# A change to a kernel

A Trainium2 kernel in raw Bass. Each change is traced through the code before it is run; then its result is given, and at the end why.

## The inputs

From the reference program:

~~~python
D_MODEL = 2048
BATCH = 1
SEQ = 256
DEPTH = 1
DEC_BATCH = 8
DEC_SEQ = 8
PAST_LEN = 2048
PAGE_SIZE = 128
LRU_WIDTH = D_MODEL // 2
LRU_BLOCKS = 16
LRU_BLOCK = LRU_WIDTH // LRU_BLOCKS
LRU_C = 8.0
CONV_WIDTH = 4
DN_HEAD_DIM = 128
DN_HEADS = (D_MODEL // 2) // DN_HEAD_DIM
DN_DK = DN_HEAD_DIM
DN_DV = DN_HEAD_DIM
DN_QK = DN_HEADS * DN_DK
DN_VW = DN_HEADS * DN_DV
DN_CHUNK = 64
POOL_WIDTH = D_MODEL // 2
POOL_WINDOWS = (2, 4, 8, 16)
POOL_GROUPS = 4
POOL_GROUP = POOL_WIDTH // POOL_GROUPS
POOL_BUF = 15
D_FF = 4 * D_MODEL
EPS = 1e-6
IN_SPLITS = (LRU_WIDTH, LRU_WIDTH, DN_QK, DN_QK, DN_VW, DN_VW, DN_HEADS, DN_HEADS, POOL_WIDTH, D_MODEL, D_MODEL, D_MODEL)
D_IN = sum(IN_SPLITS)
kernel_name = 'hybrid_rglru_deltanet_pool_step'
~~~

The reference program's inputs, by name, type and shape:

~~~text
x_prompt: float32 [1, 256, 2048]
x_sample: float32 [8, 8, 2048]
state_lru_h: float32 [1, 8, 1024]
state_lru_conv: float32 [1, 8, 3, 1024]
state_dn_s: float32 [1, 8, 8, 128, 128]
state_dn_conv: float32 [1, 8, 3, 3072]
state_pool: float32 [1, 8, 15, 1024]
norm_mix: float32 [1, 2048]
w_in: float32 [1, 2048, 13328]
lru_conv_w: float32 [1, 4, 1024]
lru_conv_b: float32 [1, 1024]
lru_gate_a_w: float32 [1, 16, 64, 64]
lru_gate_a_b: float32 [1, 1024]
lru_gate_x_w: float32 [1, 16, 64, 64]
lru_gate_x_b: float32 [1, 1024]
lru_lambda: float32 [1, 1024]
dn_conv_w: float32 [1, 4, 3072]
dn_a_log: float32 [1, 8]
dn_dt_bias: float32 [1, 8]
dn_norm_w: float32 [1, 128]
pool_w: float32 [1, 4, 256, 256]
pool_scale: float32 [1, 1024]
w_br_lru: float32 [1, 1024, 2048]
w_br_dn: float32 [1, 1024, 2048]
w_br_pool: float32 [1, 1024, 2048]
w_out: float32 [1, 2048, 2048]
norm_mlp: float32 [1, 2048]
w_up: float32 [1, 2048, 8192]
w_down: float32 [1, 8192, 2048]
norm_final: float32 [2048]
~~~

## The kernel

This version passes the check below. Parts that the changes do not touch are left out, as marked.

~~~python
from contextlib import ExitStack
import numpy as np
import concourse.bass as bass
from concourse import mybir
ALU = mybir.AluOpType
ACT = mybir.ActivationFunctionType
F32 = mybir.dt.float32
F32R = mybir.dt.float32r
P = 128
D = 2048
NP, DB, DT = 256, 8, 8
NS = DB * DT
N = NP + NS
W = D // 2
FF = 4 * D
KD, KW = D // P, W // P
HEADS = W // P
# ... lines 18 to 27 left out
C_MIX, C_MLP, C_FIN, C_CW = 0, KD, 2 * KD, 3 * KD
# ... lines 29 to 36 left out
QKV_N, QKV_T = 2, 0
LRU_N, LRU_T = QKV_N + 6 * 8, QKV_T + 6 * 4
GPL_N, GPL_T = LRU_N + 4 * 8, LRU_T + 4 * 4
POOL_N, POOL_T = GPL_N + 4 * 12, GPL_T + 4 * 8
GPP_N, GPP_T = POOL_N + 16, POOL_T + 8
# ... lines 42 to 48 left out
    def link(self, ins):
        ins.then_inc(self.sem, 1)
        self.n += 1
        if self.loop is None:
            self.eng.wait_ge(self.sem, self.n)
        else:
            it, start, first, per = self.loop
            self.eng.wait_ge(self.sem, it * per + (self.n - first * per))
# ... lines 57 to 63 left out
def cols(t, index, width, lo=0, n=None, rows=P):
    n = width if n is None else n
    if isinstance(index, int):
        return t[0:rows, index * width + lo:index * width + lo + n]
    return t[0:rows, bass.ds(index * width + lo, n)]
def build(nc, A):
    with ExitStack() as ctx:
        place = [(nc.sbuf_base + 31) // 32 * 32]
        def sb(name, n, dt=F32):
            t = nc.alloc_sbuf_tensor_at(name, [P, n], dt, offset=place[0])
            place[0] += (4 * n + 31) // 32 * 32
            return t
        at_raw = place[0]
        RAW, HI = sb("raw", RING * TILE), sb("hi", RING * TILE, F32R)
        LO = nc.alloc_sbuf_tensor_at("lo", [P, RING * TILE], F32R, offset=at_raw)
        XH, XL = sb("x_hi", KD * N, F32R), sb("x_lo", KD * N, F32R)
        OH, OL = sb("o_hi", KW * N, F32R), sb("o_lo", KW * N, F32R)
        MG = sb("merged", KD * N)
        at_qkv = place[0]
        QKV = sb("qkv", 24 * N)
        SCR = sb("scratch", 24 * N)
# ... lines 85 to 89 left out
        V0 = 16 * N
        PRM = sb("params", NPAR)
        R = sb("rms_scale", N)
        GS = sb("gate", 2 * N)
        RN, BG = sb("qk_scale_rows", N), sb("beta_gamma_rows", N)
        RS, SELS = sb("rows_split", 2 * N, F32R), sb("row_pickers", 2 * P, F32R)
        COL = sb("token_columns", 3 * 56)
        MASKI = sb("mask_incl", N)
        LM = sb("level_masks", 6 * P)
        M1T = sb("mask_first_t", P)
# ... lines 100 to 105 stand in the diff
        RC = sb("pool_recip", GROUPS * 16)
# ... lines 107 to 112 stand in the diff
        CV, TR, TI, TH, G2, GL, AA = (scr(2336 + 2 * N * i, 2 * N) for i in range(7))
        GWT = scr(2336 + 14 * N, 4 * P)
        SEG = scr(2336 + 14 * N + 4 * P, N, 16)
        ROW = [SCR[0:16, 2976 + N * i:2976 + N * (i + 1)] for i in (0, 1, 2, 3, 6, 7, 8, 9, 10, 11)]
        SQ8, SQA = MG[:, 0:8 * N], MG[:, 0:2 * N]
        GQ = (G2, G2, G2, MG[:, 14 * N:16 * N])
        HR = nc.alloc_sbuf_tensor_at("head_rows", [P, 2 * N], F32R, offset=at_qkv + 4 * 24 * N)
        RM = [HR[:, 0:N], HR[:, N:2 * N]]
# ... lines 121 to 129 stand in the diff
        SS = scr(o + 14 * P, DB * P)
        assert o + 22 * P == 24 * N
        UP = scr(0, 910)
        SA, SB_ = scr(910, 910), scr(1820, 910)
        DD = scr(2730, 2 * N)
        PW = scr(3370, GROUPS * 2 * GW_)
        PI, PO = scr(5418, KW * DB * PB), scr(6378, KW * (DB + 1) * PB)
        ZT, O1 = scr(0, 2 * N), scr(2 * N, 2 * N)
        RO = scr(4 * N, N, 16)
        ZR = nc.alloc_sbuf_tensor_at("z_rows", [P, 2 * N], F32R, offset=at_qkv + 4 * 29 * N)
        ZRM = [ZR[:, 0:N], ZR[:, N:2 * N]]
        OSQ = scr(7 * N, 8 * N)
        OV, OT = scr(7 * N, N, 16), scr(8 * N, N, 16)
        RT = [scr(15 * N, N), scr(16 * N, N)]
# ... lines 144 to 148 left out
        AX = [ctx.enter_context(nc.psum_tensor(f"aux{i}", [P, 512], F32)) for i in range(4)]
# ... lines 150 to 154 left out
        (const_loaded, conv_in_loaded, ones_ready, masks_ready, xhi_ready, xlo_ready, sq_used, var_ready, sqrt_ready) = map(sem, (
# ... lines 156 to 159 left out
        prefix_ready, tail_copied, conv_ready, th_ready, qkv_ready = map(sem, (
            "prefix_ready", "tail_copied", "conv_ready", "th_ready", "qkv_ready"))
        (row_a, row_b, row_c, row_d, row_e, row_f, row_g, row_psum, row_cols, row_beg, qk_sq) = map(sem, (
# ... lines 163 to 171 left out
        (rm_ready, bc_psum, dt_ready, dt_exp, dtm_ready, qg_ready, khat_ready, vt_ready, tok_psum, tok_scaled,
         lt_ready, xt_psum, x_ready, y_psum, y_ready, z_psum, uw_psum, w0_ready, s1_psum, s1_ready, ws_ready,
         w1_psum, w_ready, fin_psum, dn_done, ss_loaded, ss_stored) = map(sem, (
# ... lines 175 to 188 left out
        out_stored, y_stored = sem("out_stored"), sem("y_stored")
# ... lines 190 to 192 left out
        def _(sp):
# ... lines 194 to 196 left out
            def load(n0, per, it, j, w, row, col):
# ... lines 198 to 201 left out
                rows = w[row:row + 512] if isinstance(row, int) else w[bass.ds(row, 512)]
# ... lines 203 to 207 left out
            def qkv(it):
                for j in range(8):
                    load(QKV_N, 8, it, j, A["w_in"], j % 4 * 512, it * 512 + (Q0 + j // 4 * 256))
            def lru(it):
                for j in range(8):
                    load(LRU_N, 8, it, j, A["w_in"], j % 4 * 512, it * 256 + (XL0, GL0)[j // 4])
# ... lines 214 to 266 left out
        def _(pool):
            ch = Chain(pool, pool_step)
# ... lines 269 to 275 left out
            pool.memset(ident[:], 0.0)
            pool.memset(MASKI[:], 1.0)
            pool.memset(LM[:], 1.0)
            pool.memset(M1T[:], 1.0)
            pool.memset(BM[:], 1.0)
# ... lines 281 to 286 stand in the diff
                pool.memset(RC[:, 16 * g:16 * (g + 1)], 1.0 / (2 << g))
            ch.link(pool.memset(F16[:], 0.0))
            pool.memset(EONE[:, 15:16], 1.0)
            ch.link(pool.memset(SELS[0:8, 0:P].bitcast(F32), 1.0))
            ch.link(pool.memset(SELS[32:40, 0:P].bitcast(F32), 1.0))
# ... lines 292 to 321 left out
            pool.dma_start(CI, A["conv_in"]).then_inc(conv_in_loaded, 16)
            pool.dma_start(GWT, A["gates"][:, 0:4 * P]).then_inc(gw_loaded, 16)
# ... lines 324 to 330 left out
                level_mask(level)
            select(M1T[:], [[-2, P // 2], [0, 2]], 0, 1)
# ... lines 333 to 338 stand in the diff
                                         ALU.mult, ALU.add)
                ch.link(ins)
                ins = pool.tensor_tensor(ID2[r:r + 16, :], ident[r:r + 16, r:r + 8], ident[r:r + 16, r + 8:r + 16],
                                         ALU.add)
                if r == 0:
                    ch.link(ins)
# ... lines 345 to 347 left out
            def history(strip, strips_done, ct, evac):
                if strips_done is not None:
                    pool.wait_ge(conv_ready, strips_done)
                    pool.wait_ge(tail_copied, strips_done)
# ... lines 352 to 357 left out
                for m in range(2):
                    pool.tensor_copy(cols(CO, ct, 27, 27 * m, 3), PAD[m][:, NP:NP + 3])
                    ins = pool.tensor_copy(
                        cols(CO, ct, 27, 27 * m + 3, 24).rearrange("p (b t) -> p b t", b=DB),
                        PAD[m][:, NP + 3:347].rearrange("p (b t) -> p b t", b=DB)[:, :, DT:DT + 3])
                ins.then_inc(tail_copied, 1)
            history(0, None, 0, 2 + BANKS)
            with pool.Fori(1, 12) as s:
                history(s, s, s * 2, s * 2 + (2 + BANKS))
# ... lines 367 to 374 stand in the diff
                    ins = pool.tensor_copy(cols(LHO, it, 18, 9 * m + 1, 8),
                                           TR[:, m * N + NP + DT - 1:(m + 1) * N:DT])
                ins.then_inc(lho_copied, 1)
            def gate_weights(it):
                pool.wait_ge(gates_psum, it)
                pool.dma_start(GWT, cols(A["gates"], it, 4 * P)).then_inc(gw_loaded, 16)
            lru(0)
# ... lines 382 to 390 stand in the diff
                for i in range(2):
                    ins = pool.tensor_scalar(RM[i], RS[:, i * N:(i + 1) * N].bitcast(F32), ID2[:, h:h + 1],
                                             None, ALU.mult)
                return ins
            def head(h, following):
                pool.dma_start(SS.rearrange("p (b v) -> p b v", b=DB), A["s_in"][:, h].rearrange("b k v -> k b v")) \
                    .then_inc(ss_loaded, 16)
                pool.wait_ge(dt_exp, h + 1)
# ... lines 399 to 405 stand in the diff
                pool.dma_start(A["s_out"][:, h].rearrange("b k v -> k b v"),
                               SS.rearrange("p (b v) -> p b v", b=DB)).then_inc(ss_stored, 16)
                pool.dma_start(A["p_out"][h], S1).then_inc(ss_stored, 16)
                pool.wait_ge(ss_stored, h * 32 + 32)
            def clear_rows():
                for t in (XT, LT, XX, YY, QKD):
                    pool.memset(t[NS:P, NP:N], 0.0)
# ... lines 413 to 427 stand in the diff
            pool.dma_start(PW, A["pool_w"]).then_inc(pool_loaded, 16)
            ups = UP.rearrange("p (m c) -> p m c", m=2)
            ch.link(pool.memset(ups[:, :, 0:PB], 0.0))
            pool.wait_ge(pool_loaded, 32)
            samples = [ups[:, m, PB + NP:455].rearrange("p (b t) -> p b t", b=DB) for m in range(2)]
            for g in range(GROUPS):
# ... lines 434 to 443 left out
                for m in range(2):
                    c = 2 * g + m
                    pool.tensor_copy(PO[:, c * 135:c * 135 + PB], ups[:, m, NP:NP + PB])
                    ins = pool.tensor_copy(
                        PO[:, c * 135 + PB:(c + 1) * 135].rearrange("p (b t) -> p b t", b=DB),
                        samples[m][:, :, DT:DT + PB])
                ins.then_inc(ptail_copied, 1)
            pool.wait_ge(ptail_copied, GROUPS)
            pool.dma_start(A["pool_out"], PO).then_inc(out_stored, 16)
# ... lines 453 to 458 stand in the diff
                if s:
                    pool.wait_ge(zb_psum, s)
# ... lines 461 to 465 left out
            pool.dma_start(X2, A["x"]).then_inc(x2_loaded, 16)
# ... lines 467 to 493 left out
        def qkv_steps(rms, silu, rows):
            steps = {0: [rms], 1: [lambda: silu(0)], 4: [lambda: silu(1)]}
            for s in range(2, 11):
# ... lines 497 to 502 stand in the diff
        def dn_place(k, peeled):
            if peeled:
# ... lines 505 to 509 left out
        def dn_steps(step, h, late):
            steps = {}
# ... lines 512 to 517 left out
        def _(act):
            ch = Chain(act, act_step)
            act.dma_start(PRM[:], A["params"]).then_inc(const_loaded, 16)
            act.dma_start(LH0[:], A["lru_h0"]).then_inc(const_loaded, 16)
            def split(n0, per, it, j):
# ... lines 523 to 526 left out
                act.activation(HI[:, slot * TILE:(slot + 1) * TILE], RAW[:, slot * TILE:(slot + 1) * TILE],
                               ACT.Copy).then_inc(hi_ready, 1)
            def root(n, rows=P):
                act.wait_ge(var_ready, n)
                act.activation(*n_root[n - 1], ACT.Sqrt).then_inc(sqrt_ready, 1)
# ... lines 532 to 534 left out
            for g in range(4):
# ... lines 536 to 538 left out
                for k in range(4 * g, 4 * g + 4):
                    if k % 2 == 0:
                        act.wait_ge(x_loaded[k // 2], 16)
                    act.activation(XH[:, k * N:(k + 1) * N], MG[:, k * N:(k + 1) * N], ACT.Copy,
                                   scale=PRM[:, C_MIX + k:C_MIX + k + 1]).then_inc(xhi_ready, 1)
                split(0, 8, 0, 2 * g + 1)
                for i in (2 * g, 2 * g + 1):
                    act.activation(QKV[:, 2 * i * N:2 * (i + 1) * N], MG[:, 2 * i * N:2 * (i + 1) * N],
                                   ACT.Square).then_inc(sqx_ready, 1)
            def silu(strip):
                act.wait_ge(conv_ready, strip + 1)
                act.activation(TH, CV, ACT.Tanh).then_inc(th_ready, 1)
            def row_scalars(part):
                if part == 1:
                    act.wait_ge(row_c, 1)
                    act.activation(ROW[6], ROW[4], ACT.Ln)
                    act.activation(F16[:, 24:32], F16[:, 16:24], ACT.Ln).then_inc(row_d, 1)
                    return
                if part in (4, 5, 6):
                    return
                if part == 2:
                    act.wait_ge(row_e, 1)
                    act.activation(ROW[8], ROW[7], ACT.Exp, scale=-1.0).then_inc(row_f, 1)
                    return
                if part == 3:
                    act.wait_ge(row_cols, 1)
                    for c, n in enumerate((P, P, NS)):
                        ins = act.activation(COL[0:n, c * 56 + 48:c * 56 + 56], COL[0:n, c * 56 + 8:c * 56 + 16],
                                             ACT.Exp)
                    ins.then_inc(row_beg, 1)
                    return
                act.wait_ge(row_a, 1)
                act.activation(ROW[2], ROW[0], ACT.Tanh, scale=0.5)
# ... lines 572 to 580 stand in the diff
                    act.activation(GS[:, 0:1], ones[:, 0:1], ACT.Sqrt)
                    steps[n][0]()
                if n + 1 < 40:
# ... lines 584 to 598 stand in the diff
                    for m in range(2):
                        act.activation(TR[:, m * N:(m + 1) * N], AX[2 * m][:, 0:N], ACT.Tanh, scale=0.5,
                                       bias=cols(PRM, it, 2, C_GA + m, 1))
                        ins = act.activation(TI[:, m * N:(m + 1) * N], AX[2 * m + 1][:, 0:N], ACT.Tanh, scale=0.5,
                                             bias=cols(PRM, it, 2, C_GX + m, 1))
                    ins.then_inc(gate_tanh, 1)
                elif k == 1:
# ... lines 606 to 608 left out
                    act.activation(G2, AA, ACT.Square).then_inc(a_ready, 1)
                elif k == 2:
                    act.wait_ge(m_ready, it + 1)
                    act.activation(TR, TH, ACT.Sqrt, scale=-1.0).then_inc(root_ready, 1)
                elif k == 3:
                    act.wait_ge(evacuated, it * 4 + (LRU_T + 4 + BANKS))
                    act.activation(GQ[it], GL, ACT.Square).then_inc(gsq_ready, 1)
                elif k == 4:
                    act.wait_ge(gin_ready, it + 1)
                    act.activation(GQ[it], GQ[it], ACT.Tanh, scale=0.7978845608028654).then_inc(gth_ready, 1)
                elif k == 5:
                    act.wait_ge(of_ready, it + 1)
                    act.activation(cols(OH, it, 2 * N), GL, ACT.Copy).then_inc(ohi_ready, 1)
# ... lines 622 to 630 stand in the diff
                act.wait_ge(evacuated, it * 8 + (t0 + 4 * s + 2 + BANKS))
                act.activation(GS[:], GS[:], ACT.Tanh, scale=0.5).then_inc(gate_ready, 1)
            def dn_step(h, k):
                if k == 0:
                    act.wait_ge(bc_psum, h + 1)
                    act.wait_ge(dt_ready, h + 1)
                    act.activation(DTM, DTM, ACT.Exp).then_inc(dt_exp, 1)
                    act.activation(EG, AX[2][:, 0:N], ACT.Exp)
                    act.activation(VT, cols(QKV, h, N, V0), ACT.Copy).then_inc(vt_ready, 1)
                elif k == 1:
                    act.wait_ge(tok_psum, h + 1)
                    for c, n in enumerate((P, P, NS)):
                        act.activation(VB[0:n, c * P:(c + 1) * P], AX[2][0:n, c * P:(c + 1) * P], ACT.Copy,
                                       scale=cols(COL, h, 1, c * 56 + 16, 1, n))
                    for c, n in enumerate((P, P, NS)):
                        act.activation(KBG[0:n, c * P:(c + 1) * P], AX[3][0:n, c * P:(c + 1) * P], ACT.Copy,
                                       scale=cols(COL, h, 1, c * 56 + 48, 1, n))
                    for c, n in enumerate((P, P, NS)):
                        ins = act.activation(KDC[0:n, c * P:(c + 1) * P], AX[3][0:n, c * P:(c + 1) * P], ACT.Copy,
                                             scale=cols(COL, h, 1, c * 56 + 40, 1, n))
                    ins.then_inc(tok_scaled, 1)
                elif k == 15:
                    act.wait_ge(uw_psum, h + 1)
# ... lines 654 to 660 stand in the diff
            def gated(it, n0, t0, h0, after):
                if it == 0:
                    own = {8: [lambda: gate(0, 0, t0, 0)], 10: [lambda: dn_step(h0, 0)], 11: [lambda: dn_step(h0, 1)]}
                else:
                    own = joined({8: [lambda: gate(it, 0, t0, 0)]}, dn_steps(dn_step, it + h0, False))
# ... lines 666 to 673 left out
            def pool_hi(g):
                act.wait_ge(of_ready, 4 + g + 1)
                act.activation(OH[:, 2 * g * N:2 * (g + 1) * N], DD, ACT.Copy).then_inc(ohi_ready, 1)
# ... lines 677 to 680 left out
            def o_squares():
                act.wait_ge(dn_done, HEADS)
                act.activation(OSQ, QKV[:, V0:V0 + 8 * N], ACT.Square).then_inc(osq_ready, 1)
            def z_gate(s):
                act.wait_ge(evacuated, Z_T + 2 * s + 2 + BANKS)
                act.activation(ZT, GS[:], ACT.Tanh, scale=0.5).then_inc(zr_tanh, 1)
                act.wait_ge(of_ready, 8 + s + 1)
                act.activation(OH[:, 2 * s * N:2 * (s + 1) * N], O1, ACT.Copy).then_inc(ohi_ready, 1)
            walk(split, Z_N, 16, 0, 16, {**late(3, GPP_T, 4), 4: [o_squares], 6: [lambda: root(3)],
                                         8: [lambda: z_gate(0)], 12: [lambda: z_gate(1)], 16: [lambda: z_gate(2)]})
            def merged_hi(strip):
                act.wait_ge(merged_ready, strip + 1)
# ... lines 693 to 702 left out
            def residual(s):
# ... lines 704 to 706 left out
                act.activation(GS[:], cols(X2, s, 2 * N), ACT.Square).then_inc(sq2_ready, 1)
                for m in range(2):
                    ins = act.activation(cols(XH, s, 2 * N, m * N, N), cols(X2, s, 2 * N, m * N, N), ACT.Copy,
                                         scale=cols(PRM, s, 2, C_MLP + m, 1))
# ... lines 711 to 716 left out
            def relu2(it, s):
# ... lines 718 to 721 left out
                act.activation(OH[:, 2 * s * N:2 * (s + 1) * N], HF, ACT.Copy).then_inc(hf_ready, 1)
# ... lines 723 to 725 left out
            def last_squares(d):
                act.wait_ge(evacuated, 7 * 24 + MLP_T + 8 + 2 * d + 2 + BANKS)
                act.wait_ge(sq2_used, 8 + d)
                act.activation(GS[:], X2[:, 2 * d * N:2 * (d + 1) * N], ACT.Square).then_inc(sq2_ready, 1)
                if d < 6:
                    for c in (2 * d, 2 * d + 1):
                        ins = act.activation(MG[:, c * N:(c + 1) * N], X2[:, c * N:(c + 1) * N], ACT.Copy,
                                             scale=PRM[:, C_FIN + c:C_FIN + c + 1])
# ... lines 734 to 749 left out
        def _(dve):
            ch = Chain(dve, dve_step)
            link = ch.link
            dve.sem_inc(lo_ready, RING)
            dve.sem_inc(evacuated, BANKS)
            def tt(out, a, b, op):
                return dve.tensor_tensor(out, a, b, op)
# ... lines 757 to 759 left out
            def stt(out, a, s, b, op0, op1):
                return dve.scalar_tensor_tensor(out=out, in0=a, scalar=s, in1=b, op0=op0, op1=op1)
            def split(n0, per, it, j):
                slot = (n0 + it * per + j) % RING
                dve.wait_ge(hi_ready, it * per + (n0 + j + 1))
                t = slice(slot * TILE, (slot + 1) * TILE)
# ... lines 766 to 773 stand in the diff
                link(tt(t2, t1, t1, ALU.mult))
                link(tt(t2, t2, t0, ALU.mult))
                link(ts(t2, t2, -0.5, ALU.mult, 1.5, ALU.add))
                ins = tt(out, t1, t2, ALU.mult)
                if rows_scale is not None:
                    link(ins)
                    ins = ts(out, out, rows_scale, ALU.mult)
                return ins
# ... lines 782 to 785 left out
            for g in range(4):
                split(0, 8, 0, 2 * g)
                for k in range(4 * g, 4 * g + 4):
                    dve.wait_ge(xhi_ready, k + 1)
                    c = slice(k * N, (k + 1) * N)
                    stt(XL[:, c], MG[:, c], PRM[:, C_MIX + k:C_MIX + k + 1], XH[:, c].bitcast(F32),
                        ALU.mult, ALU.subtract).then_inc(xlo_ready, 1)
# ... lines 793 to 797 left out
            tt(QKV[:, 0:N], QKV[:, 0:N], QKV[:, N:2 * N], ALU.add).then_inc(sqx_sum, 1)
            def rms_first():
                dve.wait_ge(sq_used, 1)
# ... lines 801 to 810 left out
            def conv(n0, per, it, j, t, tval, strip, first, ct, bias):
                tile_done(n0, per, it, j)
                if not first:
                    dve.wait_ge(tail_copied, strip)
# ... lines 815 to 818 left out
                dve.wait_ge(prefix_ready, strip + 1)
# ... lines 820 to 834 left out
            def silu(strip):
                if strip < 2:
                    last = (0, 8, 0, 6 + strip)
                else:
                    last = (QKV_N, 8, strip // 2, 4 * (strip % 2) + 3)
                conv(*last, 2 * strip, QKV_T + 2 * strip + 2 + BANKS, strip, strip == 0, 2 * strip, None)
                dve.wait_ge(th_ready, strip + 1)
                stt(cols(QKV, strip, 2 * N), TH, 1.0, CV, ALU.add, ALU.mult).then_inc(qkv_ready, 1)
            def rows_split(i, rows):
                c = slice(i * N, (i + 1) * N)
                link(dve.tensor_copy(RS[0:16, c], rows[0:16, :]))
                link(tt(RS[32:48, c], rows[0:16, :], RS[0:16, c].bitcast(F32), ALU.subtract))
            def row_scalars(part):
# ... lines 848 to 856 left out
                elif part == 1:
# ... lines 858 to 860 left out
                    dve.sem_inc(row_c, 1)
# ... lines 862 to 867 left out
                elif part == 2:
# ... lines 869 to 878 left out
                    dve.sem_inc(row_e, 1)
# ... lines 880 to 884 left out
                elif part == 5:
# ... lines 886 to 894 left out
                    dve.sem_inc(row_g, 1)
                elif part == 3:
# ... lines 897 to 899 left out
                    link(dve.tensor_copy(COL[0:NS, 112:160], AX[0][0:NS, 96:144]))
                    dve.sem_inc(row_cols, 1)
                    dve.wait_ge(row_beg, 1)
                    for c, n in enumerate((P, P, NS)):
# ... lines 904 to 921 stand in the diff
            def lru_step(it, k):
                if k == 0:
                    dve.wait_ge(gate_tanh, it + 1)
                    for m in range(2):
                        c = slice(m * N, (m + 1) * N)
# ... lines 927 to 929 left out
                elif k == 1:
                    dve.wait_ge(a_ready, it + 1)
                    stt(TH, G2, 1.0, TH, ALU.add, ALU.mult).then_inc(m_ready, 1)
                elif k == 2:
# ... lines 934 to 948 left out
                    ins.then_inc(h_ready, 1)
# ... lines 950 to 957 left out
                elif k == 5:
                    dve.wait_ge(gth_ready, it + 1)
                    link(stt(GL, GQ[it], 1.0, GL, ALU.add, ALU.mult))
                elif k == 6:
                    dve.wait_ge(h_ready, it + 1)
                    stt(GL, TR, 0.5, GL, ALU.mult, ALU.mult).then_inc(of_ready, 1)
# ... lines 964 to 972 stand in the diff
                tile_done(n0, 12, it, 6 * s + 3)
                dve.wait_ge(evacuated, it * 8 + (t0 + 4 * s + BANKS))
                for m in range(2):
                    tt(GS[:, m * N:(m + 1) * N], MB[m][:, 0:N], R[:], ALU.mult).then_inc(evacuated, 1)
            def merge(n0, t0, g0, it, s, branch):
# ... lines 978 to 985 left out
                dve.wait_ge(evacuated, it * 8 + (t0 + 4 * s + 4 + BANKS))
# ... lines 987 to 997 left out
            def dn_step(h, k):
                if k == 0:
# ... lines 1000 to 1006 left out
                    tt(KB, KT, AX[3][:, 0:N], ALU.mult).then_inc(khat_ready, 1)
                elif k == 1:
# ... lines 1009 to 1020 left out
                    tt(XT[0:NS, NP:N], ident[0:NS, 0:NS], YY[0:NS, NP:N], ALU.subtract).then_inc(lt_ready, 1)
                    for n, c, _ in both:
                        tt(QKD[0:n, c], AX[1][0:n, c], DTM[0:n, c], ALU.mult)
                elif k == 2:
                    dve.wait_ge(xt_psum, h + 1)
                    dve.tensor_copy(XX[:, 0:NP], AX[0][:, 0:NP])
                    dve.tensor_copy(XX[0:NS, NP:N], AX[0][0:NS, NP:N]).then_inc(x_ready, 1)
# ... lines 1028 to 1046 left out
                elif k == 16:
                    dve.wait_ge(s1_psum, h + 1)
                    dve.wait_ge(s1_ready, h + 1)
                    dve.tensor_copy(WS, AX[2][:, 2 * P:3 * P]).then_inc(ws_ready, 1)
                elif k == 17:
                    dve.wait_ge(w1_psum, h + 1)
                    tt(U12[:, 0:P], U12[:, 0:P], AX[1][:, P:2 * P], ALU.add)
                    link(tt(U12[0:NS, P:2 * P], U12[0:NS, P:2 * P], AX[1][0:NS, 2 * P:3 * P], ALU.add))
                    tt(WX.rearrange("p (b v) -> p b v", b=4), U12[0:NS, None, P:2 * P].to_broadcast([NS, 4, P]),
# ... lines 1056 to 1063 stand in the diff
                        c = slice(b * P, (b + 1) * P)
                        ins = stt(SS[:, c], SS[:, c], EG[:, t:t + 1], AX[b // 4][:, b % 4 * P:(b % 4 + 1) * P],
                                  ALU.mult, ALU.add)
                    ins.then_inc(dn_done, 1)
            def gated(it, n0, t0, g0, h0, branch, after):
# ... lines 1069 to 1076 left out
            def late(it, n0, t0, g0, h0, branch):
# ... lines 1078 to 1082 left out
                steps = {2: [gate1], 4: [merge1]}
# ... lines 1084 to 1126 left out
            steps = late(3, GPL_N, GPL_T, 0, 0, 0)
            steps[8] = [lambda: pool_sums(0)]
            for g in (1, 2):
                steps[8 + 4 * g] = [lambda g=g: pool_out(g - 1), lambda g=g: pool_sums(g)]
            walk(split, POOL_N, 16, 0, 16, steps)
            gated(0, GPP_N, GPP_T, 8, 4, 1, {4: [lambda: pool_out(2), lambda: pool_sums(3)], 6: [lambda: pool_out(3)]})
            for it in range(1, 4):
# ... lines 1134 to 1140 stand in the diff
                tile_done(Z_N, 16, 0, 4 * s + 3)
                for m in range(2):
                    tt(GS[:, m * N:(m + 1) * N], MB[2 * (s % 2) + m][:, 0:N], R[:], ALU.mult).then_inc(evacuated, 1)
# ... lines 1144 to 1150 left out
                stt(O1, O1, PRM[:, C_DNW:C_DNW + 1], ZT, ALU.mult, ALU.mult).then_inc(of_ready, 1)
# ... lines 1152 to 1154 left out
            steps = late(3, GPP_N, GPP_T, 8, 4, 1)
# ... lines 1156 to 1159 left out
            dve.wait_ge(ss_stored, HEADS * 32)
# ... lines 1161 to 1223 left out
            dve.sem_inc(tok_var, 1)
# ... lines 1225 to 1241 left out
        def _(pe):
            pe.sem_inc(tile_used, RING)
# ... lines 1244 to 1247 left out
            def tile(n0, per, t0, tper, it, j, t, kb, blocks, xh, xl, wait=None, between=(), half=None):
# ... lines 1249 to 1252 left out
                for m in range(2):
                    if kb == 0:
                        pe.wait_ge(evacuated, it * tper + (t0 + t + m + 1))
# ... lines 1256 to 1263 left out
                    if half is not None and m == 0:
                        ins.then_inc(half, 1)
# ... lines 1266 to 1269 left out
            def first_tile(j):
                g, s = j // 2, j % 2
                pe.wait_ge(lo_ready, j + 1 + RING)
                for k in range(4 * g, 4 * g + 4):
                    pe.wait_ge(xlo_ready, k + 1)
# ... lines 1275 to 1280 left out
            def x_sum():
                pe.wait_ge(sqx_sum, 1)
                pe.wait_ge(ones_ready, 1)
                pe.matmul(AX[0][:, 0:N], ones[:], QKV[:, 0:N], start=True, stop=True).then_inc(sq_used, 1)
# ... lines 1285 to 1302 left out
            def strip(n0, per, t0, tper, it, j, t, xh, xl, waits=None, tiles=4, between=None):
                for i in range(tiles):
                    tile(n0, per, t0, tper, it, j + i, t, 4 * i, 4 * tiles, xh, xl,
                         None if waits is None else waits(i), (between or {}).get(j + i, ()))
            def turn_rows():
                pe.wait_ge(row_g, 1)
                for c, (n, lo, hi) in enumerate(((P, 0, P), (P, P, 2 * P), (NS, NP, N))):
                    for i, row in enumerate((ROW[9], ROW[2], ROW[8])):
# ... lines 1311 to 1329 stand in the diff
                if isinstance(it, int) and it == 0:
                    pe.wait_ge(row_beg, 2)
                for m in range(2):
                    for g in range(2):
                        ins = pe.matmul(AX[2 * m + g][:, 0:N], GWT[:, (2 * m + g) * P:(2 * m + g + 1) * P],
                                        CV[:, m * N:(m + 1) * N], start=True, stop=True)
                ins.then_inc(gates_psum, 1)
# ... lines 1337 to 1345 stand in the diff
                def mm(out, a, b):
                    return pe.matmul(out, a, b, start=True, stop=True)
                if k == 0:
# ... lines 1349 to 1357 left out
                    mm(AX[3][:, 0:N], lo, RM[1]).then_inc(bc_psum, 1)
# ... lines 1359 to 1368 left out
                elif k == 2:
# ... lines 1370 to 1372 left out
                    mm(AX[0][0:NS, NP:N], XT[:, NP:N], ident[:, 0:NS]).then_inc(xt_psum, 1)
# ... lines 1374 to 1389 left out
                elif k == 15:
# ... lines 1391 to 1393 left out
                    for c in (1, 2):
                        n, lo, hi = units[c]
                        ins = mm(AX[1][:, lo:hi], KBG[:, c * P:(c + 1) * P], XT[:, lo:hi])
                    ins.then_inc(uw_psum, 1)
                elif k == 16:
                    pe.wait_ge(w0_ready, h + 1)
# ... lines 1400 to 1420 stand in the diff
                    ins.then_inc(fin_psum, 1)
            def gated(it, n0, t0, h0, first, o0, between=None):
                between = dict(between or {})
                if h0 is not None:
                    for h in (h0, it + h0) if it == 1 else (it + h0,):
# ... lines 1426 to 1451 left out
            for g in range(GROUPS):
                strip(POOL_N, 16, POOL_T, 8, 0, 4 * g, 2 * g, XH, XL,
                      between={7: [(7, lambda: pool_product(0))], 11: [(7, lambda: pool_product(1))],
# ... lines 1455 to 1457 left out
                gated(it, GPP_N, GPP_T, 4, None, 4)
            def o_sums():
# ... lines 1460 to 1467 stand in the diff
                if s:
                    pe.wait_ge(o_ready, 8 + s)
# ... lines 1470 to 1472 left out
            for s in range(4):
                strip(Z_N, 16, Z_T, 8, 0, 4 * s, 2 * s, XH, XL,
                      between={1: [(7, o_sums)], 5: [(7, lambda: z_rows(0))], 9: [(7, lambda: z_rows(1))],
# ... lines 1476 to 1489 left out
            def mlp(it, between):
# ... lines 1491 to 1493 left out
                for j in range(16):
                    d, half = j // 4 * 2 + j % 2, j // 2 % 2
                    tile(MLP_N, 32, MLP_T, 24, it, 16 + j, 8 + 2 * d, 4 * half, 8, OH, OL,
                         (hm_ready, it * 4 + 2 * (half + 1)) if j in (0, 2) else None,
                         half=last_half if it == 7 and j == 15 else None)
# ... lines 1499 to 1517 left out
def kernel(x_prompt, x_sample, state_lru_h, state_lru_conv, state_dn_s, state_dn_conv, state_pool,
# ... lines 1519 to 1533 left out
    gates = np.zeros((P, KW, 2, P), np.float32)
# ... lines 1535 to 1550 left out
    A = {k: nc.dram_tensor("in_" + k, t.shape, F32, kind="ExternalInput").ap() for k, t in inputs.items()}
    A.update({k: nc.dram_tensor("out_" + k, s, F32, kind="ExternalOutput").ap() for k, s in outputs.items()})
    build(nc, A)
    r = run_bass_kernel_spmd(nc, [{"in_" + k: t for k, t in inputs.items()}], core_ids=[0]).results[0]
    rows = lambda k, n: r["out_" + k].reshape(P, -1, n).transpose(2, 1, 0).reshape(n, -1)
    y, conv, lru, pooled = rows("y", N), rows("conv_out", 27), rows("lru_out", 9), rows("pool_out", 135)
# ... lines 1557 to 1563 left out
~~~

## The check

Each version is built for the chip and then run in the instruction-level simulator with its race detector on. The run must end, and the outputs must be finite and agree with the reference within bounds. A version can fail by a data race, a semaphore race, a deadlock, NaN or inf, wrong values, a read of memory that it has not written, or a refusal by the build. The simulator fills memory that was never written with NaN and refuses most reads of bytes that still belong to an earlier tile.

## Change 1, to the kernel above

~~~diff
--- before.py
+++ after.py
@@ -100,6 +100,7 @@
         ident, ones = sb("ident", P), sb("ones", P)
         EONE = sb("one_column", 32)
         ID2 = sb("ident_pairs", 8)
+        SELW = sb("sample_tokens", P)
         BM = sb("batch_mask", DB)
         LH0, LHO = sb("lru_h0", KW * DB), sb("lru_h_out", KW * (DB + 1))
         NSP = sb("lru_rate", KW)
@@ -107,6 +108,8 @@
         F16 = sb("pool_first", 32)
         SMALL = sb("small", 4)
         assert place[0] <= nc.sbuf_usable_end, place[0]
+        def samples_of(t, lo):
+            return t.rearrange("p (b x) -> p b x", b=DB)[:, :, lo:lo + DT]
         def scr(lo, n, rows=P):
             return SCR[0:rows, lo:lo + n]
         CI, CO, PAD = scr(0, CT * 24), scr(768, CT * 27), [scr(1632, 347), scr(1984, 347)]
@@ -121,9 +124,9 @@
         WX = scr(2 * N, 4 * P, NS)
         VT, XX, YY = scr(2 * N, N), scr(3 * N, N), scr(4 * N, N)
         o = 5 * N + 64
-        XT, KT, QT, KB, EG, COMB, DTM, LT, QKD = (
+        XT, KT, QT, KB, EG, WK1, QG1, WQS, DTM, LT, QKD = (
             scr(o, N), scr(o + N, N), scr(o + 2 * N, N), scr(o + 3 * N, N), scr(o + 4 * N, N),
-            scr(o + 5 * N, 2 * N), scr(o + 7 * N, N), scr(o + 8 * N, N), scr(o + 9 * N, N))
+            scr(o + 5 * N, P), scr(o + 5 * N + P, P), scr(o + 5 * N + 2 * P, 32 * DB), scr(o + 7 * N, N), scr(o + 8 * N, N), scr(o + 9 * N, N))
         o += 10 * N
         VB, KBG, KDC = scr(o, 3 * P), scr(o + 3 * P, 3 * P), scr(o + 6 * P, 3 * P)
         W0, U12, S1, WS = scr(o + 9 * P, P), scr(o + 10 * P, 2 * P), scr(o + 12 * P, P), scr(o + 13 * P, P)
@@ -281,6 +284,7 @@
             pool.memset(RS[:].bitcast(F32), 0.0)
             pool.memset(SELS[:].bitcast(F32), 0.0)
             pool.memset(ID2[:], 0.0)
+            pool.memset(SELW[:], 0.0)
             pool.memset(SEG, 1.0)
             pool.memset(SMALL[:, 0:2], 1.0)
             for g in range(GROUPS):
@@ -333,6 +337,8 @@
             select(M1T[:], [[2, P // 2], [0, 2]], 0, -1)
             select(M1T[:], [[0, P // 2], [1, 2]], -1, 0)
             ch.link(pool.tensor_scalar(SMALL[:, 2:3], SMALL[:, 1:2], -1.0, 1.0, ALU.mult, ALU.add))
+            ch.link(pool.tensor_copy(SELW[:, 0:NS].rearrange("p (b t) -> p b t", b=DB),
+                                     ident.rearrange("p (b x) -> p b x", b=DB)[:, :, 0:DT]))
             ch.link(pool.tensor_tensor(BM[0:NS, 0:4], BM[0:NS, 0:4], BM[0:NS, 4:8], ALU.add))
             for r in (0, 32):
                 ins = pool.tensor_scalar(SELS[r:r + 16, P:2 * P], SELS[r:r + 16, 0:P].bitcast(F32), -1.0, 1.0,
@@ -367,8 +373,7 @@
             def lru(it):
                 history(it + 12, it + 12, it * 2 + 24, it * 4 + (LRU_T + 2 + BANKS))
                 if it == 3:
-                    pool.wait_ge(tail_copied, 16)
-                    pool.dma_start(A["conv_out"], CO).then_inc(out_stored, 16)
+                    return
                 pool.wait_ge(h_ready, it + 1)
                 for m in range(2):
                     pool.tensor_copy(cols(LHO, it, 18, 9 * m, 1), TR[:, m * N + NP - 1:m * N + NP])
@@ -382,9 +387,8 @@
             for it in range(1, 4):
                 gate_weights(it)
                 lru(it)
-            pool.wait_ge(out_stored, 16)
-            pool.wait_ge(lho_copied, 4)
-            pool.dma_start(A["lru_out"], LHO[:]).then_inc(out_stored, 16)
+            pool.wait_ge(tail_copied, 16)
+            pool.dma_start(A["conv_out"], CO).then_inc(out_stored, 16)
             def rows(h):
                 if h:
                     pool.wait_ge(bc_psum, h)
@@ -399,7 +403,9 @@
                 pool.tensor_tensor(DTM, DTM, MASKI[:], ALU.mult).then_inc(dtm_ready, 1)
                 pool.wait_ge(khat_ready, h + 1)
                 pool.wait_ge(vt_ready, h + 1)
-                pool.tensor_tensor(COMB[:, N:2 * N], QT, EG, ALU.mult).then_inc(qg_ready, 1)
+                pool.tensor_tensor(QG1, QT[:, P:2 * P], EG[:, P:2 * P], ALU.mult)
+                pool.tensor_tensor(samples_of(WQS, DT), samples_of(QT[:, NP:N], 0), samples_of(EG[:, NP:N], 0),
+                                   ALU.mult).then_inc(qg_ready, 1)
                 if following:
                     rows(h + 1).then_inc(rm_ready, 1)
                 pool.wait_ge(dn_done, h + 1)
@@ -413,15 +419,22 @@
                 for t in (VB, KBG):
                     pool.memset(t[NS:P, 2 * P:3 * P], 0.0)
                 ch.link(pool.memset(U12[NS:P, P:2 * P], 0.0))
-            def half(h0):
+            def clear_decay():
                 ch.link(pool.memset(DTM, 0.0))
                 pool.sem_inc(rm_ready, 1)
+            def half(h0):
+                ch.link(pool.memset(WQS, 0.0))
                 clear_rows()
                 for h in range(h0, h0 + 3):
                     head(h, True)
                 head(h0 + 3, False)
             pool.wait_ge(row_beg, 2)
             rows(0)
+            pool.wait_ge(h_ready, 4)
+            clear_decay()
+            pool.wait_ge(lho_copied, 4)
+            pool.dma_start(A["lru_out"], LHO[:]).then_inc(out_stored, 16)
+            pool.wait_ge(out_stored, 32)
             pool.wait_ge(o_ready, 4)
             half(0)
             pool.dma_start(PI, A["pool_in"]).then_inc(pool_loaded, 16)
@@ -453,6 +466,7 @@
             pool.wait_ge(out_stored, 48)
             pool.wait_ge(o_ready, 8)
             rows(4)
+            clear_decay()
             half(4)
             pool.wait_ge(ro_ready, 1)
             for s in range(4):
@@ -497,6 +511,7 @@
                 steps[4 * s - 1] = [lambda s=s: silu(s)]
             for i, part in enumerate((0, 1, 6, 2, 4, 5)):
                 steps[10 + 4 * i] = [lambda part=part: rows(part)]
+            steps[38] = [lambda: rows(3)]
             return steps
         def down_tile(d):
             return 16 + d // 2 * 4 + 2 + d % 2
@@ -572,9 +587,21 @@
                 act.activation(ROW[3], ROW[1], ACT.Exp).then_inc(row_b, 1)
                 act.activation(NSP[:], F16[:, 8:16], ACT.Exp)
                 act.activation(SMALL[:, 3:4], PRM[:, C_ALOG:C_ALOG + 1], ACT.Exp).then_inc(row_b, 1)
+            def qk_squares(i):
+                if i == 0:
+                    act.wait_ge(qkv_ready, 8)
+                    act.wait_ge(xlo_ready, KD)
+                for r in range(4 * i, 4 * i + 4):
+                    if r >= 8:
+                        act.wait_ge(sq_used, 1 + r - 7)
+                    act.activation(SQ8[:, r % 8 * N:(r % 8 + 1) * N], QKV[:, r * N:(r + 1) * N],
+                                   ACT.Square).then_inc(qk_sq, 1)
             for j in range(2):
                 split(BA_N, 2, 0, j)
             steps = qkv_steps(lambda: root(1), silu, row_scalars)
+            for i, n in enumerate((28, 29, 30, 32)):
+                steps.setdefault(n, []).append(lambda i=i: qk_squares(i))
+            steps[37] = [lambda: root(2)]
             split(QKV_N, 8, 1, 0)
             for n in range(40):
                 if n == 0:
@@ -584,15 +611,6 @@
                     split(QKV_N, 8, 1 + (n + 1) // 8, (n + 1) % 8)
                 for step in steps.get(n, ()) if n else ():
                     step()
-            def qk_squares(i):
-                if i == 0:
-                    act.wait_ge(qkv_ready, 8)
-                    act.wait_ge(xlo_ready, KD)
-                for r in range(4 * i, 4 * i + 4):
-                    if r >= 8:
-                        act.wait_ge(sq_used, 1 + r - 7)
-                    act.activation(SQ8[:, r % 8 * N:(r % 8 + 1) * N], QKV[:, r * N:(r + 1) * N],
-                                   ACT.Square).then_inc(qk_sq, 1)
             def lru_step(it, k):
                 if k == 0:
                     act.wait_ge(gates_psum, it + 1)
@@ -622,9 +640,7 @@
                     act.wait_ge(lho_copied, it + 1)
             def lru(it, after):
                 walk_ahead(split, LRU_N, 8, it, 8, after)
-            lru(0, {**{i + 1: [lambda i=i: qk_squares(i)] for i in range(3)},
-                    4: [lambda: silu(11), lambda: qk_squares(3)],
-                    6: [lambda: row_scalars(3)], 7: [lambda: root(2)]})
+            lru(0, {4: [lambda: silu(11)]})
             for it in range(1, 4):
                 lru(it, lru_steps(lru_step, it - 1))
             def gate(it, s, t0, g0):
@@ -654,7 +670,8 @@
                     act.activation(W0, AX[0][:, 0:P], ACT.Copy)
                     act.activation(U12[:, 0:P], AX[0][:, P:2 * P], ACT.Copy)
                     act.activation(U12[0:NS, P:2 * P], AX[0][0:NS, 2 * P:3 * P], ACT.Copy)
-                    act.activation(COMB[:, P:N], AX[1][:, P:N], ACT.Copy, scale=-1.0).then_inc(w0_ready, 1)
+                    act.activation(samples_of(WQS, 0), samples_of(AX[1][:, NP:N], 0), ACT.Copy, scale=-1.0)
+                    act.activation(WK1, AX[1][:, P:2 * P], ACT.Copy, scale=-1.0).then_inc(w0_ready, 1)
                 elif k == 16:
                     act.wait_ge(s1_psum, h + 1)
                     act.activation(S1, AX[2][:, 0:P], ACT.Copy).then_inc(s1_ready, 1)
@@ -766,8 +783,10 @@
                 tt(LO[:, t], RAW[:, t], HI[:, t].bitcast(F32), ALU.subtract).then_inc(lo_ready, 1)
             def tile_done(n0, per, it, j):
                 dve.wait_ge(tile_used, it * per + (n0 + j + 1 + RING))
-            def rsqrt(n, ss, t0, t1, t2, out, inv_n, rows_scale=None):
+            def rsqrt(n, ss, t0, t1, t2, out, inv_n, rows_scale=None, more=()):
                 link(ts(t0, ss, inv_n, ALU.mult, EPS, ALU.add))
+                for part in more:
+                    link(stt(t0, part, inv_n, t0, ALU.mult, ALU.add))
                 dve.sem_inc(var_ready, 1)
                 dve.wait_ge(sqrt_ready, n)
                 link(dve.reciprocal(t1, t1))
@@ -904,18 +923,20 @@
                         b = c * 56
                         ins = tt(COL[0:n, b + 48:b + 56], COL[0:n, b + 48:b + 56], COL[0:n, b + 16:b + 24], ALU.mult)
                     link(ins)
+            def row_norms():
+                dve.wait_ge(sq_used, 1 + 16)
+                link(rsqrt(2, AX[1][0:16, 0:N], ROW[4], ROW[5], ROW[6], RN[0:16, :], 1.0, SMALL[0:16, 0:1],
+                           [AX[1][32 * j:32 * j + 16, 0:N] for j in (1, 2, 3)]))
+                rows_split(0, RN)
+                dve.sem_inc(row_beg, 1)
             for j in range(2):
                 split(BA_N, 2, 0, j)
             steps = qkv_steps(rms_first, silu, row_scalars)
+            steps[37] = [row_norms]
             for n in range(40):
                 split(QKV_N, 8, 1 + n // 8, n % 8)
                 for step in steps.get(n, ()):
                     step()
-            def row_norms():
-                dve.wait_ge(sq_used, 1 + 16)
-                link(rsqrt(2, AX[1][0:16, 0:N], ROW[4], ROW[5], ROW[6], RN[0:16, :], 1.0, SMALL[0:16, 0:1]))
-                rows_split(0, RN)
-                dve.sem_inc(row_beg, 1)
             def lru_conv(it):
                 conv(LRU_N, 8, it, 3, 0, it * 4 + (LRU_T + 2 + BANKS), it + 12, False, it * 2 + 24,
                      [cols(PRM, it, 2, C_CB + m, 1) for m in range(2)])
@@ -964,9 +985,15 @@
                 else:
                     dve.wait_ge(ohi_ready, it + 1)
                     tt(cols(OL, it, 2 * N), GL, cols(OH, it, 2 * N).bitcast(F32), ALU.subtract).then_inc(o_ready, 1)
+                    if it < 3:
+                        return
+                    for m in range(2):
+                        dve.tensor_copy(cols(LHO, it, 18, 9 * m, 1), TR[:, m * N + NP - 1:m * N + NP])
+                        ins = dve.tensor_copy(cols(LHO, it, 18, 9 * m + 1, 8), TR[:, m * N + NP + DT - 1:(m + 1) * N:DT])
+                    ins.then_inc(lho_copied, 1)
             def lru(it, after):
                 walk(split, LRU_N, 8, it, 8, {**after, 8: [lambda: lru_conv(it)]})
-            lru(0, {4: [lambda: silu(11)], 6: [lambda: row_scalars(3)], 7: [row_norms]})
+            lru(0, {4: [lambda: silu(11)]})
             for it in range(1, 4):
                 lru(it, lru_steps(lru_step, it - 1))
             def gate(n0, t0, it, s):
@@ -1056,8 +1083,7 @@
                        BM[0:NS, 0:4, None].to_broadcast([NS, 4, P]), ALU.mult).then_inc(w_ready, 1)
                 elif k == 18:
                     dve.wait_ge(fin_psum, h + 1)
-                    dve.tensor_copy(cols(QKV, h, N, V0, NP), AX[3][:, 0:NP])
-                    tt(cols(QKV, h, N, V0 + NP, NS), AX[3][:, NP:N], WS[:, NS:2 * NS], ALU.add)
+                    dve.tensor_copy(cols(QKV, h, N, V0), AX[3][:, 0:N])
                     stt(S1, S1, EG[:, NP - 1:NP], AX[2][:, 0:P], ALU.mult, ALU.add)
                     for b in range(DB):
                         t = NP + DT * b + DT - 1
@@ -1134,7 +1160,8 @@
                 gated(it, GPP_N, GPP_T, 8, 4, 1, late(it - 1, GPP_N, GPP_T, 8, 4, 1))
             def o_norm():
                 dve.wait_ge(o_ss_psum, 1)
-                link(rsqrt(3, AX[2][0:16, 0:N], OV, OT, RT[0][0:16], RO, 1.0 / P))
+                link(rsqrt(3, AX[2][0:16, 0:N], OV, OT, RT[0][0:16], RO, 1.0 / P,
+                      more=[AX[2][32 * j:32 * j + 16, 0:N] for j in (1, 2, 3)]))
                 rows_split(0, RO)
                 dve.sem_inc(ro_ready, 1)
             def z_out(s):
@@ -1311,19 +1338,23 @@
                         ins = pe.transpose(AX[0][0:n, c * 48 + i * 16:c * 48 + (i + 1) * 16], row[:, lo:hi],
                                            ident[0:16, 0:16])
                 ins.then_inc(row_psum, 1)
-            def qkv(it):
+            def qkv(it, between):
                 for s in range(2):
-                    strip(QKV_N, 8, QKV_T, 4, it, 4 * s, 2 * s, XH, XL)
-            for it in range(1, 6):
-                qkv(it)
+                    strip(QKV_N, 8, QKV_T, 4, it, 4 * s, 2 * s, XH, XL, between=between)
             def qk_sums(i):
                 if i == 0:
                     pe.wait_ge(qkv_ready, 8)
                     pe.wait_ge(masks_ready, 1)
-                for r in range(4 * i, 4 * i + 4):
-                    pe.wait_ge(qk_sq, r + 1)
-                    pe.matmul(AX[1][0:16, 0:N], EONE[:, 15 - r:31 - r], SQ8[:, r % 8 * N:(r % 8 + 1) * N],
-                              start=r == 0, stop=r == 15).then_inc(sq_used, 1)
+                pe.wait_ge(qk_sq, 4 * i + 4)
+                for j in range(4):
+                    r = 4 * i + j
+                    ins = pe.matmul(AX[1][32 * j:32 * j + 16, 0:N], EONE[:, 15 - r:31 - r],
+                                    SQ8[:, r % 8 * N:(r % 8 + 1) * N], start=i == 0, stop=i == 3)
+                ins.then_inc(sq_used, 4)
+            for it in range(1, 4):
+                qkv(it, {})
+            qkv(4, {5: [(7, lambda: qk_sums(0))], 6: [(7, lambda: qk_sums(1))], 7: [(7, lambda: qk_sums(2))]})
+            qkv(5, {1: [(7, lambda: qk_sums(3))], 2: [(7, turn_rows)]})
             def gates(it):
                 pe.wait_ge(gw_loaded, it * 16 + 16)
                 pe.wait_ge(conv_ready, it + 13)
@@ -1337,9 +1368,7 @@
             def lru(it, between):
                 strip(LRU_N, 8, LRU_T, 4, it, 0, 0, XH, XL, between=between)
                 strip(LRU_N, 8, LRU_T, 4, it, 4, 2, XH, XL, between=between)
-            lru(0, {0: [(7, lambda: qk_sums(0))], 1: [(7, lambda: qk_sums(1)), (7, turn_rows)], 2: [(7, lambda: qk_sums(2))],
-                    3: [(7, lambda: qk_sums(3))], 7: [(7, lambda: gates(0))]})
-            for it in range(1, 4):
+            for it in range(4):
                 lru(it, {7: [(7, lambda: gates(it))]})
             units = ((P, 0, P), (P, P, 2 * P), (NS, NP, N))
             def dn_step(h, k, first):
@@ -1400,21 +1429,24 @@
                     pe.wait_ge(qg_ready, h + 1)
                     pe.wait_ge(ss_loaded, h * 16 + 16)
                     mm(AX[3][:, 0:P], W0, QKD[:, 0:P])
-                    for b in range(DB):
-                        c = slice(NP + DT * b, NP + DT * (b + 1))
-                        mm(AX[2][:, 2 * P:3 * P].rearrange("p (a t) -> p a t", a=2)[:, :, DT * b:DT * (b + 1)],
-                           SS[:, b * P:(b + 1) * P], COMB.rearrange("p (a t) -> p a t", a=2)[:, :, c])
+                    for r in range(2):
+                        for j in range(4):
+                            b = 2 * j + r
+                            pe.matmul(AX[2][32 * j:32 * (j + 1), 2 * P:3 * P], WQS[:, 32 * b - 16 * r:32 * b - 16 * r + 32],
+                                      SS[:, b * P:(b + 1) * P], start=r == 0, stop=r == 1)
                     mm(AX[2][:, 0:P], KDC[:, 0:P], W0).then_inc(s1_psum, 1)
                 elif k == 17:
                     pe.wait_ge(s1_ready, h + 1)
                     pe.wait_ge(ws_ready, h + 1)
-                    mm(AX[1][:, P:2 * P], COMB[:, P:2 * P], S1)
-                    pe.transpose(AX[1][0:NS, 2 * P:3 * P], WS[:, 0:NS], ident[:]).then_inc(w1_psum, 1)
+                    mm(AX[1][:, P:2 * P], WK1, S1)
+                    mm(AX[1][:, 2 * P:3 * P], SELW[:], WS).then_inc(w1_psum, 1)
                 elif k == 18:
                     pe.wait_ge(w_ready, h + 1)
-                    pe.matmul(AX[3][:, P:2 * P], S1, COMB[:, N + P:N + 2 * P], start=True, stop=False)
+                    pe.matmul(AX[3][:, P:2 * P], S1, QG1, start=True, stop=False)
                     pe.matmul(AX[3][:, P:2 * P], U12[:, 0:P], QKD[:, P:2 * P], start=False, stop=True)
-                    mm(AX[3][:, NP:N], U12[:, P:2 * P], QKD[:, NP:N])
+                    pe.matmul(AX[3][:, NP:N], U12[:, P:2 * P], QKD[:, NP:N], start=True, stop=False)
+                    pe.matmul(AX[3][:, NP:N], WS, ident.rearrange("p (b x) -> p b x", b=DB)[:, :, DT:2 * DT],
+                              start=False, stop=True)
                     mm(AX[2][:, 0:P], KDC[:, P:2 * P], U12[:, 0:P])
                     for i in range(2):
                         ins = mm(AX[i][:, 0:512], KDC[32 * i:32 * (i + 1), 2 * P:3 * P], WX[32 * i:32 * (i + 1), :])
@@ -1460,8 +1492,9 @@
                 pe.wait_ge(osq_ready, 1)
                 pe.wait_ge(dn_done, HEADS)
                 for h in range(HEADS):
-                    ins = pe.matmul(AX[2][0:16, 0:N], EONE[:, 15 - h:31 - h], OSQ[:, h * N:(h + 1) * N],
-                                    start=h == 0, stop=h == HEADS - 1)
+                    j = h % 4
+                    ins = pe.matmul(AX[2][32 * j:32 * j + 16, 0:N], EONE[:, 15 - h:31 - h], OSQ[:, h * N:(h + 1) * N],
+                                    start=h < 4, stop=h >= 4)
                 ins.then_inc(o_ss_psum, 1)
             def z_rows(s):
                 pe.wait_ge(zm_ready, s + 1)
~~~

### Trace

1. Hunks in order.
   - Adds SELW (128 fp32 columns) and the helper samples_of.
   - COMB (2N columns) becomes WK1 (P), QG1 (P) and WQS (32*DB).
   - Pool: memset of SELW, then a copy of ident columns into it.
   - Pool lru: `it == 3` returns early; the lru_out store moves, with its wait for lho_copied 4, behind clear_decay.
   - Pool head: QG1 and WQS products. clear_decay is split from half, and WQS gets a memset.
   - qkv_steps gains step 38, rows(3).
   - ACT: qk_squares at steps 28, 29, 30, 32; root(2) at 37; lru(0) keeps only silu(11).
   - ACT dn_step 15 writes WQS and WK1.
   - DVE: rsqrt takes `more`; row_norms moves to step 37; LHO copy at it 3; dn_step 18 is one copy.
   - PE: qk_sums over four quadrants of AX[1], moved into qkv(4)/qkv(5) with turn_rows; lru loops 0..3; dn_step 16 to 18 in token-major form; o_sums over four quadrants of AX[2].

2. Sizes. N = 320, P = 128. The new pieces end at o+5N+2P+256 = o+5N+512, inside the old o+5N+640. SELW adds 512 bytes per partition; the total cannot be formed, since lines are left out.

3. WQS layout. samples_of splits 256 columns into 8 blocks of 32. Block b holds -W at 32b..32b+7, QG at 32b+8..32b+15, zero after that from `pool.memset(WQS, 0.0)`. With r=0, j=0, b=0 the weights are columns 0..31, so W and QG land on rows 0..15. With r=1, j=0, b=1 the slice is 16..47: 16 zero columns, then W_1 and QG_1 on rows 16..31. The last trip is b=7: 208..239, output partitions 96..127. Row 16b+t is W and row 16b+8+t is QG. This closes.

4. PSUM bits there. `start=r == 0` clears bank × quadrant j once, and r=1 adds in the same quadrant. The Trainium skill page on PSUM says that groups in different quadrants of one bank are independent. The later `mm(AX[2][:, 0:P], ...)` clears bits after these groups have stopped and leaves their data.

5. Token selection. SELW[16b+t, 8b+t] = 1, so SELW.T @ WS gives W token rows 0..63 and zeros below, as the U12 add expects. At k 18, `ident...[:, :, DT:2 * DT]` picks rows 16b+8+t, giving the QG part transposed to [v, token], accumulated on the U12 product. The math agrees with the removed add of WS[:, NS:2*NS].

6. qk_sums values. EONE[:, 15-r:31-r] has its one at position r. Row r gets its sum only in quadrant r%4 and zero in the rest; rsqrt adds the four. stt takes a PSUM in0 at partition 32j and an SBUF in1 at 0, so the two SBUF inputs never differ in start. o_sums: h<4 starts each quadrant, h>=4 adds. Fine.

7. Does `ins.then_inc(sq_used, 4)` build? The page's rule of thumb is an increment of 1 for compute semaphores; whether the builder refuses 4 is not shown. Counts: x_sum gives 1, then 5, 9, 13, 17. ACT waits for up to 5 at r=11 and up to 9 at r=15; DVE waits for 17. The counts fit.

8. Deadlock among the moved steps? Step n is 8*(it-1)+j. PE runs qk_sums(0) in tile 29, (1) in 30, (2) in 31, (3) in 33, turn_rows in 34. ACT squares 0 at step 28 need qkv_ready 8, from silu(7) at step 27. Squares 2 at step 30 need 5, given in tile 29. Squares 3 at step 32 need 9, given in tile 30. Row_norms at 37 needs 17, given in tile 33. ACT root(2) at 37 pairs with it. turn_rows needs row_g, which comes from part 5 at step 30. No cycle.

9. row_beg, whose order of use has changed. There are two increments:
   - ACT part 3: `act.wait_ge(row_cols, 1)`, three Exp writes to COL[.., c*56+48 : c*56+56], `ins.then_inc(row_beg, 1)`.
   - DVE row_norms: `dve.sem_inc(row_beg, 1)`.
   DVE part 3 does `dve.sem_inc(row_cols, 1)`, `dve.wait_ge(row_beg, 1)`, then `tt(COL[0:n, b + 48:b + 56], COL[0:n, b + 48:b + 56], COL[0:n, b + 16:b + 24], ALU.mult)`.

10. Before the change the order in lru(0) was `6: row_scalars(3)`, `7: row_norms`. At the wait row_beg was 0 until ACT's Exp completed, so value 1 meant the Exp data.

11. After the change `steps[37] = [row_norms]` and `steps[38] = [lambda: rows(3)]`. DVE runs 37 first: row_beg becomes 1 by its own sem_inc. At 38 it copies COL from AX[0], raises row_cols, and `dve.wait_ge(row_beg, 1)` is already true. The multiply on COL columns 48..55 then starts with nothing tying it to ACT. ACT starts its Exp only after row_cols, the instant DVE is released too.

12. Does another wait order them? The lines between wait and multiply are the `for c, n` loop and `b = c * 56`. ACT's other signals to DVE near there, hi_ready from its splits and sqrt_ready from root(2) at 37, are issued before the Exp. Nothing closes it. ACT writes COL[.., 48:56] while DVE reads and rewrites the same bytes: a write against a read and a write, unordered on every schedule.

13. Which kind of race? ACT's increment follows row_cols, itself after DVE's increment, so the two increments are ordered and value 1 is always DVE's. The semaphore use is deterministic; the memory access is the unordered part. The printed copy fills columns up to 48 of a block (112:160 for c=2), so columns 48..55 may also be unwritten when read, which would give NaN.

14. Later consumers: PE gates and Pool wait `row_beg, 2`. That is now met by the Exp, without DVE's multiply. PE k 0 and ACT's KBG scale from COL come much later.

15. Remaining places. lho_copied: Pool gives 1..3 and DVE the fourth; Pool waits for 4 before the lru_out store. clear_decay writes DTM at 12N+64 = 3904..4223, inside TI (3616..4255), after h_ready 4; TR at 2976..3615 is untouched while DVE copies from it. Before half(0), `pool.wait_ge(out_stored, 32)` orders the CO store ahead of the clears.

16. Ranking. The row_beg swap is certain in program order and is met at the end of the qkv phase, before any delta-net head runs. A NaN from the same read is its consequence. The then_inc of 4 is only a possible build refusal. The forecast is a data race on COL between ACT's Exp and DVE's multiply.

Verdict before the run: it fails with a data race (chance of passing: 4 in 100).

### Result

The version read memory that it had not written, or went out of bounds.

~~~text
RuntimeError: Attempt to read data for sbuf tensor token_columns_68 (id: 25) accessed memory that's uninitialized
~~~

## Trying a fix

Steps 9 to 13 found it: token_columns_68 is COL. With row_norms at 37 and rows(3) at 38, row_norms meets `dve.wait_ge(row_beg, 1)`, so DVE reads columns b+48 to b+55 before ACT's Exp writes them. Likewise, clear_decay's rm_ready lost its out_stored wait, although VT (640..959) overlaps CO (768..1631).

~~~diff
--- before.py
+++ after.py
@@ -432,4 +432,5 @@
             rows(0)
             pool.wait_ge(h_ready, 4)
+            pool.wait_ge(out_stored, 16)
             clear_decay()
             pool.wait_ge(lho_copied, 4)
@@ -512,5 +513,5 @@
             for i, part in enumerate((0, 1, 6, 2, 4, 5)):
                 steps[10 + 4 * i] = [lambda part=part: rows(part)]
-            steps[38] = [lambda: rows(3)]
+            steps[37] = [lambda: rows(3)]
             return steps
         def down_tile(d):
@@ -602,5 +603,5 @@
             for i, n in enumerate((28, 29, 30, 32)):
                 steps.setdefault(n, []).append(lambda i=i: qk_squares(i))
-            steps[37] = [lambda: root(2)]
+            steps[38] = [lambda: root(2)]
             split(QKV_N, 8, 1, 0)
             for n in range(40):
@@ -933,5 +934,5 @@
                 split(BA_N, 2, 0, j)
             steps = qkv_steps(rms_first, silu, row_scalars)
-            steps[37] = [row_norms]
+            steps[38] = [row_norms]
             for n in range(40):
                 split(QKV_N, 8, 1 + n // 8, n % 8)
~~~

With rows(3) at 37 on both engines, row_beg 1 is the Exp again, and row_norms raises 2 after the multiply. ACT reaches root(2) only at 38, so neither engine waits in a cycle; turn_rows runs in tile 34. The out_stored wait counts only the conv_out store, issued earlier, before VT may be written. No space is added. The main risk is a second fault in the rewritten delta-net steps or the earlier use of AX[1], hidden so far. Chance of passing: 72 in 100.

The patched version passed the check.

The run confirms the patched version in the simulator; it was not run on a chip. The step swap cures the read and keeps the overlap, with `row_norms` and `root(2)` one step later. The `out_stored` hunk was not tested alone, and the link from `rm_ready` to the write of VT rests on left-out lines. It gives up the overlap of `clear_decay()` with the CO store. The later wait for 32 now adds only the `lru_out` store and could probably go.

## Why change 1 failed

The deciding rule is in the code: a counting wait does not tell which increment met it. Before the change `row_norms` came after part 3, so the first increment could only be the Exp's. The `out_stored` hunk has a like rule: a compute engine may write over a buffer only once it knows the store that reads it to be complete, here through the store's semaphore, and the removed `pool.wait_ge(out_stored, 16)` gave that order ahead of `rm_ready`.

A chip would be harmed too. The Trainium skill's architecture page says the engines run in parallel and order only through semaphores, so the multiply could use stale bytes or be overwritten by the Exp.

The trace in hindsight. Steps 9 to 12 reached the cause. The error is in step 16, which ranked the race first, and in step 13, which named the unwritten read but expected a NaN from it. The check lists a read of never-written memory as a failure of its own. Step 11 had the order needed: VectorE passes its wait at once, while ScalarE must first see `row_cols`, so the read very probably meets bytes with no earlier write.

The possible build refusal of `ins.then_inc(sq_used, 4)` in steps 7 and 16 did not occur: the patched version keeps that line and passed. Step 15 missed a likely second hazard: `wait_ge(out_stored, 32)` orders the `CO` store only ahead of `half(0)`, while `clear_decay` has already raised `rm_ready`.

To carry over. When a change reorders two blocks that both increment one semaphore, recount which increment meets each threshold. If a wait is overtaken, its bytes have had no earlier writer and the read can run before the first write, an uninitialized read may be reported rather than the race.
